# A change to a kernel

A Trainium2 kernel in raw Bass for eight cores. Each change is traced through the code before it is run; then its result is given, and at the end why.

## The inputs

From the reference program:

~~~python
D_MODEL = 2048
BATCH = 4
SEQ = 2048
DEPTH = 1
CHUNK = 64
HGRN_WIDTH = D_MODEL // 2
HGRN_HEAD_DIM = 128
HGRN_HEADS = HGRN_WIDTH // HGRN_HEAD_DIM
GMLP_WIDTH = D_MODEL // 2
GMLP_CHUNK = 128
GMLP_HEADS = 8
GMLP_HEAD_DIM = GMLP_WIDTH // GMLP_HEADS
D_FF = 4 * D_MODEL
PLE_DIM = 256
EPS = 1e-6
kernel_name = "hybrid_hgrn2_gmlp_gated_block"
def setup_inputs(seed: int = 0) -> dict:
    key = jax.random.key(seed)
    ks = jax.random.split(key, 24)
    f32 = jnp.float32
    n_in = 4 * HGRN_WIDTH + 2 * GMLP_WIDTH + 2 * D_MODEL
    def nrm(k, shape, fan_in):
        return jax.random.normal(k, shape, f32) * (fan_in ** -0.5)
    def gain(k, shape):
        return 1.0 + 0.02 * jax.random.normal(k, shape, f32)
    return {
        "x": jax.random.normal(ks[0], (BATCH, SEQ, D_MODEL), f32),
        "p": jax.random.normal(ks[1], (DEPTH, BATCH, SEQ, PLE_DIM), f32),
        "norm_mix": gain(ks[2], (DEPTH, D_MODEL)),
        "w_in": nrm(ks[3], (DEPTH, D_MODEL, n_in), D_MODEL),
        "lb_logits": 0.1 * jax.random.normal(ks[4], (DEPTH + 1, HGRN_WIDTH), f32),
        "hgrn_norm": gain(ks[5], (DEPTH, HGRN_HEAD_DIM)),
        "w_a_out": nrm(ks[6], (DEPTH, HGRN_WIDTH, D_MODEL), HGRN_WIDTH),
        "gmlp_ln_g": gain(ks[7], (DEPTH, GMLP_WIDTH)),
        "gmlp_ln_b": 0.02 * jax.random.normal(ks[8], (DEPTH, GMLP_WIDTH), f32),
        "w_spatial": nrm(ks[9], (DEPTH, GMLP_HEADS, GMLP_CHUNK, GMLP_CHUNK), GMLP_CHUNK),
        "b_spatial": gain(ks[10], (DEPTH, GMLP_HEADS, GMLP_CHUNK)),
        "w_b_out": nrm(ks[11], (DEPTH, GMLP_WIDTH, D_MODEL), GMLP_WIDTH),
        "w_o": nrm(ks[12], (DEPTH, D_MODEL, D_MODEL), D_MODEL),
        "norm_ffn": gain(ks[13], (DEPTH, D_MODEL)),
        "w_ff1": nrm(ks[14], (DEPTH, D_MODEL, D_FF), D_MODEL),
        "w_ff2": nrm(ks[15], (DEPTH, D_FF, D_MODEL), D_FF),
        "norm_ple": gain(ks[16], (DEPTH, D_MODEL)),
        "w_ple_gate": nrm(ks[17], (DEPTH, D_MODEL, D_MODEL), D_MODEL),
        "w_ple_proj": nrm(ks[18], (DEPTH, PLE_DIM, D_MODEL), PLE_DIM),
        "norm_final": gain(ks[19], (D_MODEL,)),
    }
~~~

## The kernel

This version passes the check below. Parts that the changes do not touch are left out, as marked.

~~~python
from contextlib import ExitStack
import numpy as np
import concourse.bass as bass
import concourse.mybir as mybir
from concourse.bass_utils import run_bass_kernel_spmd
F32 = mybir.dt.float32
BF16 = mybir.dt.bfloat16
AF = mybir.ActivationFunctionType
ALU = mybir.AluOpType
D = 2048
T = 1024
NH = 8
# ... lines 13 to 15 left out
C_GMIX, C_GFFN, C_GPLE, C_GFIN, C_L0, C_L1, C_HN, C_LNG, C_LNB, C_ID, C_MASK, NCV = 0, 16, 32, 48, 64, 72, 80, 81, 89, 97, 225, 353
# ... lines 17 to 63 left out
LOADS = load_order()
LOAD_AT = {what: i for i, (what, blk, n) in enumerate(LOADS)}
def pack_weights(ws):
    blks = weight_blocks()
    out = np.zeros((len(blks), 128, BLK), np.float32)
    for i, (name, r0, K, cols) in enumerate(blks):
        kc = K // 128
        if name == "w_ab":
            c0, ncl = cols[0]
# ... lines 73 to 82 left out
class Signal:
    def __init__(self, nc, marks, name, step=1):
        self.sem = nc.alloc_semaphore(name=name)
        self.step, self.value = step, 0
        self.marks = marks.setdefault(name, {})
    def on(self, *event):
        self.value += self.step
        self.marks[event] = self.value
        return self.sem, self.step
    def also(self, *event):
        self.marks[event] = self.value
    def after(self, *event):
        return self.sem, self.marks.get(event, 1)
def mixer_order():
    out = [("V", 1, i) for i in range(8)] + [("V", 0, i) for i in range(8)] + [("V", 2, i) for i in range(8)]
    values = [(i + j, a) for i in (0, 4) for a in range(2) for j in range(4)]
    for X in range(10):
        a, b = X - 2, X - 1
        for k in range(8):
# ... lines 102 to 105 left out
            if k == 4:
# ... lines 107 to 112 left out
                if 0 <= a < NH:
                    out.append(("onorm", a))
                if X < NH:
                    out.append(("logf", X))
            if 0 <= b < NH:
                out += [[], [], [], [], [], [], [("tk", b)], [("tkp", b)]][k]
            if X < NH:
                out.append([("fp", X, 0), ("fp", X, 1), ("f", X, 0), ("f", X, 1), ("q", X, 0), ("q", X, 1), ("g", X, 0),
                            ("g", X, 1)][k])
                if X == 5 and k < 7:
                    out += [("V", 3, k)] if k < 6 else [("V", 3, 6), ("V", 3, 7)]
            else:
                g = 8 * (X - 8) + k
# ... lines 126 to 139 stand in the diff
    nc = bass.Bass("TRN2", target_bir_lowering=False)
    xT_d = nc.dram_tensor("xT", [D, T], F32, kind="ExternalInput").ap()
    xpT_d = nc.dram_tensor("xpT", [D, T], F32, kind="ExternalInput").ap()
    pT_d = nc.dram_tensor("pT", [256, T], F32, kind="ExternalInput").ap()
    wb_d = nc.dram_tensor("wb", [NBLK, 128, BLK], F32, kind="ExternalInput").ap()
# ... lines 145 to 151 stand in the diff
    RP = es.enter_context(nc.sbuf_tensor("RP", [128, 16384], BF16))
    RQ = es.enter_context(nc.sbuf_tensor("RQ", [128, 16384], BF16))
    RW = es.enter_context(nc.sbuf_tensor("RW", [128, NSLOT * BLK], BF16))
    RC = es.enter_context(nc.sbuf_tensor("RC", [128, 3712], F32))
    PS = [es.enter_context(nc.psum_tensor(f"ps{i}", [128, 512], F32)) for i in range(8)]
    PE = Signal(nc, marks, "pe_done")
    ACT = Signal(nc, marks, "act_done")
    DVE = Signal(nc, marks, "dve_done")
    POOL = Signal(nc, marks, "pool_done")
    CVL = Signal(nc, marks, "cv_loaded", 16)
    WL = [Signal(nc, marks, f"w_loaded{s}", 16) for s in range(NSLOT)]
    UL = [Signal(nc, marks, f"u_loaded{p}", 16) for p in range(4)]
    U2L = [Signal(nc, marks, f"u2_loaded{p}", 16) for p in range(2)]
    XL = [Signal(nc, marks, f"x_loaded{i}", 16) for i in range(9)]
    XPL = [Signal(nc, marks, f"xp_loaded{i}", 16) for i in range(8)]
    BSPL = Signal(nc, marks, "bsp_loaded", 16)
# ... lines 168 to 174 stand in the diff
    def c3(ap, t=1024):
        return ap.rearrange("p (c t) -> p c t", t=t)
    XT = c3(RX[:, :])
    HT = c3(RH[:, :])
    RPv = c3(RP[:, :])
    RQv = c3(RQ[:, :])
    WS = [RW[:, s * BLK:(s + 1) * BLK] for s in range(NSLOT)]
    CV = RC[:, 0:NCV]
    RSTD = RC[:, 360:1384]
    RSTDH = [RSTD[:, 0:512], RSTD[:, 512:1024]]
    SQ = [RC[:, 1384 + i * 256:1384 + (i + 1) * 256].bitcast(BF16) for i in range(2)]
    ACC = RC[:, 1896:2920]
    RSTDP = [RC[:, 1896:2408], RC[:, 3200:3712]]
    RSTDPT = RC[:, 3136:3144]
    RMASK = RC[:, 2408:2920].bitcast(BF16)
    ONESB = RC[:, 2920:2984].bitcast(BF16)
    IDB = RC[:, 2984:3048].bitcast(BF16)
# ... lines 192 to 195 left out
    MISC = RC[:, 3192:3200]
    EPSC = MISC[:, 1:2]
    MHALF = MISC[:, 2:3]
    MASKF = CV[:, C_MASK:C_MASK + 128]
    def half(hf):
        return slice(hf * 512, (hf + 1) * 512)
    XPIECES = [(0, 1), (1, 2)] + [(c, c + 2) for c in range(2, 16, 2)]
    def piece_of(c):
        return next(i for i, (c0, c1) in enumerate(XPIECES) if c0 <= c < c1)
    def rxf(at, n=1024):
        return RX[:, at:at + n]
    def rxb(at, n=1024):
        return RX[:, at:at + n // 2].bitcast(BF16)
    VP = c3(rxb(0, 4096))
# ... lines 210 to 214 left out
    KPTOK = rxb(8704)
    KT = [rxb(9216), rxb(9728)]
    QT = [rxb(10240), rxb(10752)]
    ZG = [rxb(11264), rxb(11776)]
    KTOK = rxb(12288)
    ATS = rxb(12800)
    TB = [rxb(13312 + 64 * i, 128) for i in range(8)]
# ... lines 222 to 225 left out
    VM = c3(RQ[:, 0:8192])
    OZ = c3(RQ[:, 0:8192])
    UU = c3(RQ[:, 8192:16384])
    UR = [RQ[:, i * 1024:(i + 1) * 1024].bitcast(F32) for i in range(8)]
    BT = ACC
    TMPS = [RP[:, i * 1024:(i + 1) * 1024].bitcast(F32) for i in range(2)]
    WSP = RP[:, 2048:3072]
    wsp3 = WSP.rearrange("p (h t) -> p h t", t=128)
    GVT = [RP[:, 4096 + i * 2048:4096 + (i + 1) * 2048].bitcast(F32) for i in range(2)] + [rxf(5120), rxf(2048)]
    VTG = c3(RP[:, 8192:16384])
    TMPA = [[RX[:, at + i * 512:at + (i + 1) * 512] for i in range(4)] for at in (14336, 7168)]
    PTB = c3(RP[:, 0:2048])
# ... lines 238 to 247 stand in the diff
        out = {("u", n, hf): k if k < 8 else (k - 6) % 4 for k, (n, hf) in enumerate(UG)}
        p, small = 10, 0
        for st in ORDER:
            if st[0] in ("V", "fp", "f", "q", "g", "v", "bt"):
                out[st] = p % 4
                p += 1
            elif st[0] in ("tkp", "tk", "spre", "attn", "kv") or st[0] == "sp" and st[1] < 2:
                out[st] = 4 + small % 2
                small += 1
            elif st[0] == "sp":
# ... lines 258 to 261 left out
    BANK = banks()
    V_LOAD = [("V", 0), ("V", 1), ("V", 0), ("V", 2)]
    def frees(st):
        at = LOAD_AT
# ... lines 266 to 279 left out
    def loaded(*what):
        j = LOAD_AT[what]
        return WL[j % NSLOT].after("w", j)
    def slot(*what):
        return WS[LOAD_AT[what] % NSLOT]
    def pe_program(e):
        freed = {}
        def take(bank):
            if bank in freed:
                sig, event = freed[bank]
                e.wait_ge(*sig.after(*event))
        def group(out, w3, cs, src, ts, kc=16):
            for c in range(kc):
                ins = e.matmul(out, w3[:, c, cs], src[:, c, ts], start=c == 0, stop=c == kc - 1)
            return ins
        def total(tag, at, halves=(0, 1)):
            for hf in halves:
                take(at + hf)
                e.wait_ge(*DVE.after("acc", tag, 15, hf))
                e.matmul(PS[at + hf][:, :], ONESB, SQ[hf], start=True, stop=True).then_inc(*PE.on("total", tag, hf))
                freed[at + hf] = (ACT, ("rstd_ln", tag, hf))
        e.wait_ge(*DVE.after("consts"))
        for c in range(16):
# ... lines 303 to 305 left out
            w3 = c3(slot("u", c // 8), 512)
            for n, hf in UG[:8]:
                ins = e.matmul(PS[BANK["u", n, hf]][:, :], w3[:, c % 8, n * 128:(n + 1) * 128], RPv[:, c, half(hf)],
# ... lines 309 to 315 left out
        for n, hf in UG[8:]:
# ... lines 317 to 320 left out
            w3 = c3(slot("u", n // 2), 256)
            for c in range(16):
                if (n, hf) == (4, 0) and c % 8 == 0:
                    e.wait_ge(*U2L[c // 8].after("w"))
                ins = e.matmul(PS[bank][:, :], w3[:, c, (n % 2) * 128:(n % 2 + 1) * 128], RPv[:, c, half(hf)],
# ... lines 326 to 330 left out
        def spatial(h, g4, bank):
# ... lines 332 to 334 left out
            for ii in range(4):
                i = g4 * 4 + ii
                ins = e.matmul(PS[bank][:, ii * 128:(ii + 1) * 128], VTG[:, i, h * 128:(h + 1) * 128], wsp3[:, h, :],
# ... lines 338 to 340 left out
        for st in ORDER:
            kind, h = st[0], st[1]
            bank = BANK.get(st)
            if kind == "V":
                grp, i = st[1], st[2]
                if grp == 2 and i == 2:
                    total("xp", 6)
                    take(4)
                    for k in range(8):
                        ins = e.matmul(PS[4][:, k:k + 1], SQ[k // 4][:, (k % 4) * 128:(k % 4 + 1) * 128], ONESB[:, 0:1], start=True,
# ... lines 351 to 359 left out
                for c in range(16):
# ... lines 361 to 364 left out
                    ins = e.matmul(PS[bank][:, :], src[:, c, i * 128:(i + 1) * 128], wide[c // 8][:, c % 8, :],
# ... lines 366 to 368 left out
            elif kind in ("fp", "f", "q", "g"):
# ... lines 370 to 374 left out
                w3 = c3(slot("g", h)[:, 0:2048], 128) if kind == "g" else c3(slot("fq", h), 256)
# ... lines 376 to 379 left out
            elif kind == "v":
# ... lines 381 to 386 left out
                for c in range(16):
                    ins = e.matmul(PS[bank][:, :], HT[:, c, i * 128:(i + 1) * 128], wide[c // 8][:, c % 8, :],
# ... lines 389 to 391 left out
            elif kind in ("tkp", "tk"):
# ... lines 393 to 396 left out
                for i in range(8 if kind == "tkp" else 7):
                    ins = e.transpose(ptb[:, i * 128:(i + 1) * 128], from_[:, i * 128:(i + 1) * 128], IDB)
                ins.then_inc(*PE.on(*st))
                freed[bank] = (ACT, st)
            elif kind == "spre":
# ... lines 402 to 404 left out
                for i in range(8):
                    ins = e.matmul(PS[bank][:, 0:128], KPTOK[:, i * 128:(i + 1) * 128], VP[:, h % 4, i * 128:(i + 1) * 128],
# ... lines 407 to 409 left out
            elif kind == "attn":
                take(bank)
                e.wait_ge(*DVE.after("qt", h))
                for ii in range(4):
                    ts = slice((4 * st[2] + ii) * 128, (4 * st[2] + ii + 1) * 128)
                    ins = e.matmul(PS[bank][:, ii * 128:(ii + 1) * 128], KT[h % 2][:, ts], QT[h % 2][:, ts], start=True, stop=True)
                ins.then_inc(*PE.on(*st))
                freed[bank] = (DVE, st)
            elif kind == "kv":
                take(bank)
                e.wait_ge(*ACT.after("tk", h))
                for ii in range(4 if st[2] == 0 else 3):
                    ts = slice((4 * st[2] + ii) * 128, (4 * st[2] + ii + 1) * 128)
                    ins = e.matmul(PS[bank][:, ii * 128:(ii + 1) * 128], KTOK[:, ts], VM[:, h, ts], start=True, stop=True)
                ins.then_inc(*PE.on(*st))
                freed[bank] = (DVE, st)
            elif kind == "intra":
# ... lines 427 to 429 left out
                for ii in range(4):
                    ts = slice((4 * j + ii) * 128, (4 * j + ii + 1) * 128)
                    ins = e.matmul(PS[6 + j][:, ii * 128:(ii + 1) * 128], VM[:, h, ts], ATS[:, ts], start=ii == 0, stop=False)
                ins.then_inc(*PE.on(*st))
                freed[6 + j] = (DVE, ("onorm", h, j))
            elif kind == "inter":
                j = st[2]
                for ii in range(4):
                    i = 4 * j + ii
                    e.wait_ge(*POOL.after("t", h, i))
                    ins = e.matmul(PS[6 + j][:, ii * 128:(ii + 1) * 128], TB[i], QT[h % 2][:, i * 128:(i + 1) * 128],
                                   start=False, stop=ii == 3)
                ins.then_inc(*PE.on(*st))
            elif kind == "on":
                for hf in range(2):
                    take(4 + hf)
                    e.wait_ge(*ACT.after("sqo", h, hf))
                    e.matmul(PS[4 + hf][:, :], ONESB, SQ[hf], start=True, stop=True).then_inc(*PE.on("on", h, hf))
                    freed[4 + hf] = (ACT, ("oln", h, hf))
            elif kind == "bt":
                take(bank)
                e.wait_ge(*DVE.after("wmask"))
                e.matmul(PS[bank][:, :], ONESB, WSP[:, h * 512:(h + 1) * 512], start=True, stop=True).then_inc(*PE.on(*st))
                freed[bank] = (DVE, st)
            elif kind == "sp":
                spatial(h, 0, bank)
            for j in frees(st):
                PE.also("w_free", j)
        def gate(n, hf, k):
            bank = ((2 * n + hf) % 2) * 4 + 2 * k
            take(bank)
            group(PS[bank][:, :], c3(slot("mg", n), 256), slice(k * 128, (k + 1) * 128), HT, half(hf)).then_inc(
                *PE.on("gb" if k else "ga", n, hf))
            freed[bank] = (ACT, ("sgb" if k else "sga", n, hf))
        def branch(n, hf, k):
            bank = ((2 * n + hf) % 2) * 4 + 2 * k + 1
            take(bank)
# ... lines 467 to 480 stand in the diff
        gate(1, 0, 0)
        gate(1, 0, 1)
        for h in range(4, 8):
# ... lines 484 to 489 stand in the diff
            for hf in range(2):
# ... lines 491 to 506 stand in the diff
            turn += 1
            return ((turn - 1) % 3) * 2
        def project(tag, of, src, src_done, total_of, empties):
            for n in range(16):
                w3 = c3(slot(*of, n // 2), 256)
                if n % 2 == 0:
                    e.wait_ge(*loaded(*of, n // 2))
                b = pair4()
                for hf in range(2):
                    t = 2 * n + hf
                    if total_of and t == 1:
                        total(total_of, 6)
                    take(b + hf)
                    for c in range(16):
                        if n == 0:
                            e.wait_ge(*src_done[0].after(*src_done[1], c, hf))
                        ins = e.matmul(PS[b + hf][:, :], w3[:, c, (n % 2) * 128:(n % 2 + 1) * 128], src[:, c, half(hf)],
                                       start=c == 0, stop=c == 15)
                    ins.then_inc(*PE.on(tag, n, hf))
                    freed[b + hf] = (empties[0], (empties[1], tag, n, hf))
                if n % 2:
                    PE.also("w_free", LOAD_AT[(*of, n // 2)])
        project("wo", ("wo",), RPv, (DVE, ("m",)), None, (DVE, "xadd"))
        for q in range(4):
# ... lines 531 to 561 stand in the diff
        def square(tag, n, hf):
            if n:
                if n >= 2:
                    e.wait_ge(*DVE.after("acc", tag, n - 1, hf))
                elif tag in LAST_TOTAL:
                    e.wait_ge(*PE.after(*LAST_TOTAL[tag], hf))
            elif tag in LAST_TOTAL:
                e.wait_ge(*PE.after(*LAST_TOTAL[tag], hf))
            e.activation(out=SQ[hf] if n else ACC[:, half(hf)], in_=XT[:, n, half(hf)], func=AF.Square,
                         scale=D ** -0.5).then_inc(*ACT.on("sq", tag, n, hf))
        def rstd(tag, at, to, users=(), halves=(0, 1)):
            for hf in halves:
                e.wait_ge(*PE.after("total", tag, hf))
                if users:
                    e.wait_ge(*DVE.after(*users, hf))
                e.activation(out=to[hf], in_=PS[at + hf][:, :], func=AF.Ln, bias=EPSC).then_inc(*ACT.on("rstd_ln", tag, hf))
            for hf in halves:
                e.wait_ge(*ACT.after("rstd_ln", tag, hf))
                e.activation(out=to[hf], in_=to[hf], func=AF.Exp, scale=-0.5).then_inc(*ACT.on("rstd", tag, hf))
        for c in range(16):
            e.wait_ge(*XL[piece_of(c)].after("x"))
# ... lines 583 to 587 left out
        for n, hf in UG[:4]:
            raw_u(n, hf)
        rstd("x", 0, RSTDH)
        for n, hf in UG[4:8]:
            raw_u(n, hf)
        for n, hf in U_TURN:
# ... lines 594 to 596 left out
        for st in ORDER:
            kind, h = st[0], st[1]
            ps = PS[BANK[st]][:, :] if st in BANK else None
            if kind == "V":
                grp, i = st[1], st[2]
                to = (VM[:, 0:4, :], VM[:, 4:8, :], VP, VP)[grp][:, :, i * 128:(i + 1) * 128]
                if grp == 2 and i == 0:
                    rstd("xp", 6, RSTDP)
                    e.wait_ge(*PE.after("totalt"))
                    e.activation(out=RSTDPT, in_=PS[4][:, 0:8], func=AF.Ln, bias=EPSC).then_inc(*ACT.on("rstdt_ln"))
                    e.wait_ge(*ACT.after("rstdt_ln"))
                    e.activation(out=RSTDPT, in_=RSTDPT, func=AF.Exp, scale=-0.5).then_inc(*ACT.on("rstdt"))
# ... lines 609 to 613 left out
                e.activation(out=to, in_=ps.rearrange("p (h d) -> p h d", d=128), func=AF.Copy,
                             scale=RSTDPT[:, i:i + 1] if grp >= 2 else 1.0).then_inc(*ACT.on(*st))
# ... lines 616 to 696 left out
            elif kind == "v":
# ... lines 698 to 701 left out
                if i >= 4:
                    e.wait_ge(*DVE.after("vn", i - 4))
# ... lines 704 to 708 left out
        for n in range(16):
            for hf in range(2):
                g = (2 * n + hf) % 2
                b0 = g * 4
                for k, name in ((0, "a"), (1, "b")):
# ... lines 714 to 716 left out
                    e.activation(out=TMPA[n == 1][2 * g + k], in_=PS[b0 + 2 * k][:, :], func=AF.Sigmoid).then_inc(
                        *ACT.on("sg" + name, n, hf))
        def after_add(tag, gcol):
            for n in range(16):
                for hf in range(2):
                    e.wait_ge(*DVE.after("xadd", tag, n, hf))
                    square(tag, n, hf)
                    e.activation(out=HT[:, n, half(hf)], in_=XT[:, n, half(hf)], func=AF.Copy,
                                 scale=CV[:, gcol + n:gcol + n + 1]).then_inc(*ACT.on("ht", tag, n, hf))
# ... lines 726 to 728 left out
        for q in range(4):
            H1 = RPv if q % 2 == 0 else RQv
            b_of = project_bank(1 + 2 * q)
            if q >= 2:
                e.wait_ge(*PE.after(("f2", q - 2), 15, 1))
            elif q == 0:
                e.wait_ge(*PE.after("wo", 15, 1))
            for n in range(16):
                for hf in range(2):
                    pb = PS[b_of(n) + hf][:, :]
                    e.wait_ge(*PE.after(("f1", q), n, hf))
                    e.activation(out=pb, in_=pb, func=AF.Relu).then_inc(*ACT.on("relu", q, n, hf))
                    e.wait_ge(*DVE.after("hr", q, n, hf))
                    e.activation(out=H1[:, n, half(hf)], in_=pb, func=AF.Square).then_inc(*ACT.on("h1", ("f1", q), n, hf))
                    ACT.also("h1s", q, n, hf)
            if q == 3:
# ... lines 745 to 763 stand in the diff
        e.memset(EPSC, EPS).then_inc(*DVE.on("epsc"))
        e.memset(MHALF, -0.5).then_inc(*DVE.on("mhalf"))
        e.memset(ONESB, 1.0).then_inc(*DVE.on("ones"))
        e.wait_ge(*CVL.after("cv"))
        e.tensor_copy(out=IDB, in_=CV[:, C_ID:C_ID + 128]).then_inc(*DVE.on("consts"))
        e.tensor_tensor(out=LBM1, in0=CV[:, C_L0:C_L0 + 8], in1=CV[:, C_L1:C_L1 + 8], op=ALU.subtract).then_inc(*DVE.on("lbd"))
        e.wait_ge(*ACT.after("lb"))
        e.tensor_scalar(out=OML, in0=LB, scalar1=-1.0, scalar2=1.0, op0=ALU.mult, op1=ALU.add).then_inc(*DVE.on("oml"))
        e.tensor_scalar(out=LBM1, in0=LB, scalar1=-1.0, scalar2=None, op0=ALU.add).then_inc(*DVE.on("lbm1"))
        def accumulate(tag, n, hf):
            acc = ACC[:, half(hf)]
            e.wait_ge(*ACT.after("sq", tag, n, hf))
            if n >= 2:
                e.wait_ge(*DVE.after("acc", tag, n - 1, hf))
            e.tensor_tensor(out=SQ[hf] if n == 15 else acc, in0=acc, in1=SQ[hf], op=ALU.add).then_inc(
                *DVE.on("acc", tag, n, hf))
        def rstd(tag):
            for hf in range(2):
                e.wait_ge(*ACT.after("rstd", tag, hf))
        for c in range(16):
            e.wait_ge(*XL[piece_of(c)].after("x"))
            e.tensor_scalar(out=RPv[:, c, :], in0=XT[:, c, :], scalar1=CV[:, C_GMIX + c:C_GMIX + c + 1], scalar2=None,
                            op0=ALU.mult).then_inc(*DVE.on("raw", c))
# ... lines 787 to 789 left out
        for hf in range(2):
            accumulate("x", 15, hf)
        def normalise(dst, tag, c, hf):
            e.scalar_tensor_tensor(out=dst[:, c, half(hf)], in0=XT[:, c, half(hf)], scalar=CV[:, C_GMIX + c:C_GMIX + c + 1],
                                   in1=RSTD[:, half(hf)], op0=ALU.mult, op1=ALU.mult).then_inc(*DVE.on(tag, c, hf))
        def u_scale(n, hf):
            if n < 4:
                at = UR[2 * n + hf]
                e.wait_ge(*ACT.after("ur", n, hf))
            else:
                at = PS[BANK["u", n, hf]][:, :]
                e.wait_ge(*PE.after("u", n, hf))
            e.tensor_tensor(out=at, in0=at, in1=RSTD[:, half(hf)], op=ALU.mult).then_inc(*DVE.on("um", n, hf))
        rstd("x")
        for hf in range(2):
# ... lines 805 to 824 left out
        for hf in range(2):
# ... lines 826 to 834 left out
        def spatial(h, g4, bank):
            tmp = TMPS[h % 2]
            bt = BT[:, h * 128:h * 128 + 1]
# ... lines 838 to 850 left out
        for st in ORDER:
# ... lines 852 to 937 left out
            elif kind == "vst":
                i = st[1]
                gv, sv = GVT[i % 4], STATS[i % 2]
                if i >= 2:
                    e.wait_ge(*DVE.after("vn", i - 2))
# ... lines 943 to 947 left out
            elif kind == "vn":
# ... lines 949 to 951 left out
                e.tensor_scalar(out=VTG[:, i, :], in0=gv, scalar1=sv[:, 16:17], scalar2=sv[:, 18:19], op0=ALU.subtract,
                                op1=ALU.mult).then_inc(*DVE.on("vn", i))
# ... lines 954 to 956 left out
            elif kind == "bt":
                e.wait_ge(*PE.after(*st))
                e.wait_ge(*BSPL.after("bsp"))
                for k in range(4):
                    bt = BT[:, (4 * h + k) * 128:(4 * h + k + 1) * 128]
                    e.scalar_tensor_tensor(out=bt, in0=ps[:, k * 128:(k + 1) * 128],
                                           scalar=CV[:, C_LNB + 4 * h + k:C_LNB + 4 * h + k + 1], in1=bt, op0=ALU.mult,
                                           op1=ALU.add).then_inc(*DVE.on(*st))
# ... lines 965 to 968 left out
        def merge(n, hf):
# ... lines 970 to 974 left out
            e.tensor_tensor(out=ta, in0=ta, in1=PS[b0 + 1][:, :], op=ALU.mult).then_inc(*DVE.on("ma", n, hf))
            e.wait_ge(*ACT.after("sgb", n, hf))
            e.wait_ge(*PE.after("yb", n, hf))
            e.tensor_tensor(out=tb, in0=tb, in1=PS[b0 + 3][:, :], op=ALU.mult).then_inc(*DVE.on("mb", n, hf))
            e.wait_ge(*DVE.after("mb", n, hf))
            e.tensor_tensor(out=RPv[:, n, half(hf)], in0=ta, in1=tb, op=ALU.add).then_inc(*DVE.on("m", n, hf))
        for n in range(16):
            merge(n, 0)
            merge(n, 1)
        e.wait_ge(*DVE.after("m", 15, 1))
        e.memset(MISC[:, 0:1], 0.0).then_inc(*DVE.on("fence4"))
# ... lines 986 to 993 stand in the diff
                        e.wait_ge(*last_of(n, hf))
                    e.tensor_tensor(out=XT[:, n, half(hf)], in0=XT[:, n, half(hf)], in1=PS[b_of(n) + hf][:, :],
                                    op=ALU.add).then_inc(*DVE.on("xadd", tag, n, hf))
                    if tag in ("wo", ("f2", 3)) and n >= 2:
                        accumulate(tag, n - 1, hf)
            if tag in ("wo", ("f2", 3)):
                for hf in range(2):
                    accumulate(tag, 15, hf)
        xadd("wo", 0, None)
        before = "wo"
        for q in range(4):
            b_of = project_bank(1 + 2 * q)
            if q == 0:
                rstd("wo")
            for n in range(16):
                for hf in range(2):
                    pb = PS[b_of(n) + hf][:, :]
                    e.wait_ge(*ACT.after("relu", q, n, hf))
                    e.tensor_tensor(out=pb, in0=pb, in1=RSTD[:, half(hf)], op=ALU.mult).then_inc(*DVE.on("hr", q, n, hf))
            if q == 0:
# ... lines 1014 to 1054 stand in the diff
                e.wait_ge(*PE.after("w_free", j - NSLOT))
            what, blk, n = LOADS[j]
# ... lines 1057 to 1064 stand in the diff
            cols = slice(p * 2048, (p + 1) * 2048)
            e.dma_start(out=WS[2][:, cols], in_=wb_d[2][:, cols]).then_inc(*U2L[p].on("w"))
        load(3)
        for j in range(4, 8):
            load(j)
        nxt = 8
        for st in ORDER:
            kind, h = st[0], st[1]
# ... lines 1073 to 1075 left out
            if kind == "kv":
                for i in range(4 * st[2], 4 * st[2] + 4):
# ... lines 1078 to 1082 left out
                    e.tensor_scalar(out=TB[i], in0=UF[i % 3], scalar1=WD[:, i:i + 1], scalar2=1.0, op0=ALU.mult,
                                    op1=ALU.mult).then_inc(*POOL.on("t", h, i))
            if kind == "vst":
                sv = STATS[h % 2]
                e.wait_ge(*DVE.after("vstat", h))
                e.tensor_tensor(out=sv[:, 18:19], in0=sv[:, 17:18], in1=EPSC, op=ALU.add).then_inc(*POOL.on("veps", h))
# ... lines 1089 to 1093 left out
        for j in range(nxt, len(LOADS)):
            if j == LOAD_AT["f2", 3, 0]:
                e.wait_ge(*PE.after(("f2", 2), 15, 1))
                e.dma_start(out=PTB, in_=pT_d.rearrange("(c p) t -> p c t", p=128)).then_inc(*PTL.on("pt"))
            load(j)
            if j == LOAD_AT["f2", 3, 2]:
                e.dma_start(out=c3(WPP, 2048), in_=c3(wb_d[132], 2048)).then_inc(*PPL.on("w"))
            if j in (LOAD_AT["f2", 3, 4], LOAD_AT["f2", 3, 6]):
                k = (j - LOAD_AT["f2", 3, 4]) // 2
                e.dma_start(out=c3(PG[k], 2048), in_=c3(wb_d[137 + k], 2048)).then_inc(*PGL[k].on("w"))
        e.wait_ge(*PE.after(("f2", 3), 15, 1))
        for k in (2, 3):
            e.dma_start(out=c3(PG[k], 2048), in_=c3(wb_d[137 + k], 2048)).then_inc(*PGL[k].on("w"))
    def sp_program(e):
        e.dma_start(out=CV, in_=cv_d).then_inc(*CVL.on("cv"))
# ... lines 1109 to 1133 stand in the diff
    block.gpsimd(pool_program)
    block.sync(sp_program)
    es.close()
    return nc
def build_program():
    marks = {}
    emit(marks)
    return emit(marks)
def make_in_maps(inputs):
    f = lambda a: np.ascontiguousarray(np.asarray(a, dtype=np.float32))
# ... lines 1144 to 1164 left out
    s_ = np.arange(128)[:, None]
    t_ = np.arange(128)[None, :]
    cv[:, C_MASK:C_MASK + 128] = (s_ <= t_).astype(np.float32)
    bsprow = np.ascontiguousarray(f(inputs["b_spatial"])[0].reshape(1, 1024))
    wspT = np.ascontiguousarray(f(inputs["w_spatial"])[0].transpose(2, 0, 1).reshape(128, 1024))
    maps = []
    for core in range(8):
        b, half = core // 2, core % 2
        xs = x[b, half * T:(half + 1) * T, :]
        xp = x[b, 0:T, :] if half == 1 else np.zeros((T, D), np.float32)
        maps.append({
            "xT": np.ascontiguousarray(xs.T), "xpT": np.ascontiguousarray(xp.T),
            "pT": np.ascontiguousarray(p[b, half * T:(half + 1) * T, :].T),
# ... lines 1178 to 1183 stand in the diff
    if "nc" not in _NC_CACHE:
        _NC_CACHE["nc"] = build_program()
    res = run_bass_kernel_spmd(_NC_CACHE["nc"], maps, core_ids=list(range(8)))
# ... lines 1187 to 1191 stand in the diff
~~~

## The check

Each version is built for the chip and then run in the instruction-level simulator with its race detector on. The run must end, and the outputs must be finite and agree with the reference within bounds. A version can fail by a data race, a semaphore race, a deadlock, NaN or inf, wrong values, a read of memory that it has not written, or a refusal by the build. The simulator fills memory that was never written with NaN and refuses most reads of bytes that still belong to an earlier tile.

## Change 1, to the kernel above

~~~diff
--- before.py
+++ after.py
@@ -126,14 +126,14 @@
                 out.append(("v", *values[g]))
                 if g == 1:
                     out.append(("wmask", 0))
-                if g in (5, 6):
-                    out.append(("bt", g - 5))
+                if g in (2, 3):
+                    out.append(("bt", g - 2))
+                if g >= 2 and values[g - 2][1]:
+                    out.append(("vn", values[g - 2][0]))
                 if g and values[g - 1][1]:
                     out.append(("vst", values[g - 1][0]))
-                out += [("sp", h, 0) for h in {9: (0,), 10: (1,), 12: (2,), 13: (3, 4), 14: (5, 6), 15: (7,)}.get(g, ())]
-                if g and values[g - 1][1]:
-                    out.append(("vn", values[g - 1][0]))
-    out.append(("vst", 7))
+                out += [("sp", h, 0) for h in {10: (0,), 12: (1, 2), 13: (3, 4), 14: (5, 6), 15: (7,)}.get(g, ())]
+    out += [("vn", 6), ("vst", 7)]
     out.append(("vn", 7))
     return out
 def emit(marks):
@@ -145,7 +145,7 @@
     cv_d = nc.dram_tensor("cvec", [128, NCV], F32, kind="ExternalInput").ap()
     bsp_d = nc.dram_tensor("bsprow", [1, 1024], F32, kind="ExternalInput").ap()
     wsp_d = nc.dram_tensor("wspT", [128, 1024], F32, kind="ExternalInput").ap()
-    out_d = nc.dram_tensor("outT", [D, T], F32, kind="ExternalOutput").ap()
+    out_d = nc.dram_tensor("outT", [128, 16384], F32, kind="ExternalOutput").ap()
     es = ExitStack()
     RX = es.enter_context(nc.sbuf_tensor("RX", [128, 16384], F32))
     RH = es.enter_context(nc.sbuf_tensor("RH", [128, 16384], BF16))
@@ -168,7 +168,7 @@
     WSPL = Signal(nc, marks, "wsp_loaded", 16)
     PPL = Signal(nc, marks, "pp_loaded", 16)
     PGL = [Signal(nc, marks, f"pg_loaded{j}", 16) for j in range(4, 8)]
-    XRL = [Signal(nc, marks, f"xr_loaded{i}", 16) for i in range(5)]
+    XRL = [Signal(nc, marks, f"xr_loaded{i}", 16) for i in range(8)]
     PTL = Signal(nc, marks, "pt_loaded", 16)
     OUTL = Signal(nc, marks, "out_stored", 16)
     block = es.enter_context(nc.Block())
@@ -238,10 +238,15 @@
     WPP = RP[:, 4096:8192]
     wpp3 = c3(WPP, 2048)
     PG = [RP[:, 8192:12288], RP[:, 12288:16384], RQ[:, 0:4096], RQ[:, 4096:8192]]
-    FINISH = {19 + k: range(k * 4 // 3, (k + 1) * 4 // 3) for k in range(12)}
+    PARTS = [(0, 384), (384, 768), (768, 1024)]
+    LASTOUT = [(0, 4), (4, 8), (8, 12), (12, 14), (14, 16)]
+    OUTB = RQ[:, 8192:16384].bitcast(F32)
+    FINISH = {t: [(t - 19, 0)] for t in range(19, 32)}
+    FINISH.update({36: [(13, 0), (14, 0)], 37: [(15, 0), (0, 1)]})
+    FINISH.update({38 + k: [(c, 1) for c in range(1 + k * 3 // 2, 1 + (k + 1) * 3 // 2)] for k in range(10)})
     GT = [RP[:, 2048 + i * 1024:2048 + (i + 1) * 1024].bitcast(F32) for i in range(2)]
     ORDER = mixer_order()
-    LAST_TOTAL = {"xp": ("total", "x"), "wo": ("on", NH - 1), ("f2", 3): ("total", "wo"), "pg": ("total", ("f2", 3))}
+    LAST_TOTAL = {"xp": ("total", "x"), "wo": ("on", NH - 1), ("f2", 3): ("total", "wo")}
     UG = [(n, hf) for n in range(8) for hf in range(2)]
     U_TURN = [g for pair in zip(UG[8:], UG[4:8] + UG[:4]) for g in pair]
     def banks():
@@ -467,14 +472,12 @@
             w3 = c3(slot("mab", n)[:, k * 1024:(k + 1) * 1024], 128)
             group(PS[bank][:, :], w3, slice(0, 128), UU if k else OZ, half(hf), 8).then_inc(*PE.on("yb" if k else "ya", n, hf))
             freed[bank] = (DVE, ("mb" if k else "ma", n, hf))
-        def merged(n):
-            PE.also("w_free", LOAD_AT["mg", n])
-            PE.also("w_free", LOAD_AT["mab", n])
         e.wait_ge(*loaded("mg", 0))
         gate(0, 0, 0)
         gate(0, 0, 1)
         gate(0, 1, 0)
         gate(0, 1, 1)
+        PE.also("w_free", LOAD_AT["mg", 0])
         for h in range(4):
             spatial(h, 1, (1, 3, 5, 7)[h])
         e.wait_ge(*loaded("mg", 1))
@@ -484,6 +487,7 @@
             spatial(h, 1, (1, 3, 5, 7)[h - 4])
         gate(1, 1, 0)
         gate(1, 1, 1)
+        PE.also("w_free", LOAD_AT["mg", 1])
         e.wait_ge(*DVE.after("oz", 7, 1))
         for n in range(2):
             e.wait_ge(*loaded("mab", n))
@@ -491,16 +495,19 @@
                 branch(n, hf, 0)
                 e.wait_ge(*DVE.after("spm", 7, hf))
                 branch(n, hf, 1)
-            merged(n)
+            PE.also("w_free", LOAD_AT["mab", n])
         for n in range(2, 16):
             e.wait_ge(*loaded("mg", n))
-            e.wait_ge(*loaded("mab", n))
             for hf in range(2):
                 gate(n, hf, 0)
+                gate(n, hf, 1)
+                if hf == 0:
+                    e.wait_ge(*loaded("mab", n))
+                else:
+                    PE.also("w_free", LOAD_AT["mg", n])
                 branch(n, hf, 0)
-                gate(n, hf, 1)
                 branch(n, hf, 1)
-            merged(n)
+            PE.also("w_free", LOAD_AT["mab", n])
         turn = 0
         def pair4():
             nonlocal turn
@@ -531,31 +538,56 @@
             H1 = RPv if q % 2 == 0 else RQv
             project(("f1", q), ("f1", q), HT, (ACT, ("ht", "wo")), None if q else "wo", (ACT, "h1"))
             project(("f2", q), ("f2", q), H1, (ACT, ("h1s", q)), None, (DVE, "xadd"))
-        for hf in range(2):
+        def total_part(s, at):
+            w = PARTS[s][1] - PARTS[s][0]
+            take(at)
+            e.wait_ge(*DVE.after("accp", 15, s))
+            e.matmul(PS[at][:, 0:w], ONESB, SQ[s][:, 0:w], start=True, stop=True).then_inc(*PE.on("totalp", s))
+            freed[at] = (ACT, ("rstdp_ln", s))
+        def squares_of(n):
+            if n == 0:
+                take(6)
+            e.wait_ge(*ACT.after("sqp", n, 2))
+            e.matmul(PS[6][:, 0:256], ONESB, SQ[0][:, (n % 2) * 256:(n % 2 + 1) * 256], start=n == 0, stop=n == 15).then_inc(
+                *PE.on("sqp", n))
+        for s, (t0, t1) in enumerate(PARTS):
             for n in range(16):
                 j = n // 2
                 w3 = c3(slot("pg", j) if j < 4 else PG[j - 4], 256)
-                if hf == 0 and n % 2 == 0:
+                if s == 0 and n % 2 == 0:
                     e.wait_ge(*(loaded("pg", j) if j < 4 else PGL[j - 4].after("w")))
-                b = pair4()
+                b = pair4() if s < 2 else n % 6
+                pg = PS[b][:, 0:t1 - t0]
+                pp = PS[b + 1][:, 0:t1 - t0] if s < 2 else PS[b][:, 256:512]
+                if s == 2 and n == 0:
+                    for k in range(6):
+                        take(k)
                 take(b)
                 for c in range(16):
                     if n == 0:
-                        e.wait_ge(*ACT.after("ht", ("f2", 3), c, hf))
-                    ins = e.matmul(PS[b][:, :], w3[:, c, (n % 2) * 128:(n % 2 + 1) * 128], HT[:, c, half(hf)],
-                                   start=c == 0, stop=c == 15)
-                ins.then_inc(*PE.on("pg", n, hf))
-                freed[b] = (DVE, ("gt1", n, hf))
-                if (n, hf) == (0, 0):
+                        e.wait_ge(*(ACT.after("ht", ("f2", 3), c, s) if s < 2 else DVE.after("nht", c)))
+                    ins = e.matmul(pg, w3[:, c, (n % 2) * 128:(n % 2 + 1) * 128], HT[:, c, t0:t1], start=c == 0, stop=c == 15)
+                ins.then_inc(*PE.on("pg", n, s))
+                if (n, s) == (0, 0):
                     total(("f2", 3), 6)
                     e.wait_ge(*PPL.after("w"))
                     e.wait_ge(*PTL.after("pt"))
-                take(b + 1)
-                group(PS[b + 1][:, :], wpp3, slice(n * 128, (n + 1) * 128), PTB, half(hf), 2).then_inc(*PE.on("pp", n, hf))
-                freed[b + 1] = (DVE, ("gt2", n, hf))
-                if (n, hf) == (2, 1):
-                    total("pg", 6, (0,))
-        total("pg", 6, (1,))
+                if s < 2:
+                    freed[b] = (DVE, ("gt1", n, s))
+                    take(b + 1)
+                for k in range(2):
+                    ins = e.matmul(pp, wpp3[:, k, n * 128:(n + 1) * 128], PTB[:, k, t0:t1], start=k == 0, stop=k == 1)
+                ins.then_inc(*PE.on("pp", n, s))
+                freed[b + 1 if s < 2 else b] = (DVE, ("gt2", n, s))
+                if (n, s) == (1, 1):
+                    total_part(0, 6)
+                if s == 2:
+                    if n == 2:
+                        total_part(1, 7)
+                    if n >= 2:
+                        squares_of(n - 2)
+        squares_of(14)
+        squares_of(15)
     def act_program(e):
         e.wait_ge(*DVE.after("lbd"))
         e.activation(out=LB, in_=LBM1, func=AF.Sigmoid).then_inc(*ACT.on("lb"))
@@ -745,19 +777,39 @@
                 e.wait_ge(*PE.after(("f1", 3), 15, 1))
                 after_add(("f2", 3), C_GPLE)
         rstd(("f2", 3), 6, RSTDH, ("hr", 3, 15))
-        def sigmoid(t):
-            e.wait_ge(*DVE.after("gt1", t % 16, t // 16))
-            e.activation(out=GT[t % 2], in_=GT[t % 2], func=AF.Sigmoid).then_inc(*ACT.on("gts", t % 16, t // 16))
-        for hf in range(2):
-            for n in range(16):
-                t = 16 * hf + n
-                sigmoid(t)
-                e.wait_ge(*DVE.after("xadd", "pg", n, hf))
-                square("pg", n, hf)
-                if t == 17:
-                    rstd("pg", 6, RSTDH, ("gt1", 15), (0,))
+        def square_part(n, s):
+            t0, t1 = PARTS[s]
+            e.wait_ge(*DVE.after("xadd", "pg", n, s))
+            if s == 2:
+                to = SQ[0][:, (n % 2) * 256:(n % 2 + 1) * 256]
+                e.wait_ge(*(PE.after("sqp", n - 2) if n >= 2 else PE.after("totalp", 0)))
+            else:
+                to = SQ[s][:, 0:t1 - t0] if n else ACC[:, 512 * s:512 * s + t1 - t0]
+                e.wait_ge(*(DVE.after("accp", n - 1, s) if n >= 2 else PE.after("total", ("f2", 3), s)))
+            e.activation(out=to, in_=XT[:, n, t0:t1], func=AF.Square, scale=D ** -0.5).then_inc(*ACT.on("sqp", n, s))
+        def rstd_part(s):
+            t0, t1 = PARTS[s]
+            e.wait_ge(*(PE.after("totalp", s) if s < 2 else PE.after("sqp", 15)))
+            e.wait_ge(*(DVE.after("gt1", 15, s) if s < 2 else DVE.after("nht", 15)))
+            e.activation(out=RSTD[:, t0:t1], in_=PS[(6, 7, 6)[s]][:, 0:t1 - t0], func=AF.Ln, bias=EPSC).then_inc(
+                *ACT.on("rstdp_ln", s))
+            e.wait_ge(*ACT.after("rstdp_ln", s))
+            e.activation(out=RSTD[:, t0:t1], in_=RSTD[:, t0:t1], func=AF.Exp, scale=-0.5).then_inc(*ACT.on("rstdp", s))
+        for t in range(48):
+            n, s = t % 16, t // 16
+            gt = GT[t % 2][:, 0:PARTS[s][1] - PARTS[s][0]]
+            if s < 2:
+                e.wait_ge(*DVE.after("gt1", n, s))
+                e.activation(out=gt, in_=gt, func=AF.Sigmoid).then_inc(*ACT.on("gts", n, s))
+            else:
+                e.wait_ge(*PE.after("pg", n, s))
+                e.wait_ge(*DVE.after("xadd", "pg", (t - 2) % 16, (t - 2) // 16))
+                e.activation(out=gt, in_=PS[n % 6][:, 0:256], func=AF.Sigmoid).then_inc(*ACT.on("gts", n, s))
+            square_part(n, s)
+            if t in (17, 34):
+                rstd_part(0 if t == 17 else 1)
         e.activation(out=MISC[:, 3:4], in_=EPSC, func=AF.Ln).then_inc(*ACT.on("ln_table"))
-        rstd("pg", 6, RSTDH, ("gt1", 15), (1,))
+        rstd_part(2)
     def project_bank(k):
         return lambda n: ((16 * k + n) % 3) * 2
     def dve_program(e):
@@ -986,8 +1038,8 @@
         def xadd(tag, k, last_of):
             b_of = project_bank(k)
             for n in range(16):
-                if tag == "wo" and n in (0, 4, 8, 11, 14):
-                    e.wait_ge(*XRL[(0, 4, 8, 11, 14).index(n)].after("x"))
+                if tag == "wo" and n % 2 == 0:
+                    e.wait_ge(*XRL[n // 2].after("x"))
                 for hf in range(2):
                     e.wait_ge(*PE.after(tag, n, hf))
                     if tag != "wo":
@@ -1014,41 +1066,56 @@
                 e.wait_ge(*ACT.after("ht", "wo", 15, 1))
             xadd(("f2", q), 2 + 2 * q, lambda n, hf, at=before: DVE.after("xadd", at, n, hf))
             before = ("f2", q)
-        def finish(c, hf):
+        def finish(c, s):
+            t0, t1 = PARTS[s]
             if c == 0:
-                e.wait_ge(*ACT.after("rstd", "pg", hf))
-            e.scalar_tensor_tensor(out=XT[:, c, half(hf)], in0=XT[:, c, half(hf)], scalar=CV[:, C_GFIN + c:C_GFIN + c + 1],
-                                   in1=RSTD[:, half(hf)], op0=ALU.mult, op1=ALU.mult).then_inc(*DVE.on("fin", c, hf))
-        def gate(t):
-            n, hf = t % 16, t // 16
-            gt = GT[t % 2]
-            e.wait_ge(*PE.after("pg", n, hf))
-            if t >= 2:
-                e.wait_ge(*DVE.after("xadd", "pg", (t - 2) % 16, (t - 2) // 16))
-            e.tensor_tensor(out=gt, in0=PS[((16 * 9 + t) % 3) * 2][:, :], in1=RSTD[:, half(hf)], op=ALU.mult).then_inc(
-                *DVE.on("gt1", n, hf))
+                e.wait_ge(*ACT.after("rstdp", s))
+            e.scalar_tensor_tensor(out=XT[:, c, t0:t1] if s < 2 else OUTB[:, c * 256:(c + 1) * 256], in0=XT[:, c, t0:t1],
+                                   scalar=CV[:, C_GFIN + c:C_GFIN + c + 1], in1=RSTD[:, t0:t1], op0=ALU.mult,
+                                   op1=ALU.mult).then_inc(*DVE.on("fin", c, s))
+        def accumulate_part(n, s):
+            w = PARTS[s][1] - PARTS[s][0]
+            acc = ACC[:, 512 * s:512 * s + w]
+            e.wait_ge(*ACT.after("sqp", n, s))
+            if n >= 2:
+                e.wait_ge(*DVE.after("accp", n - 1, s))
+            e.tensor_tensor(out=SQ[s][:, 0:w] if n == 15 else acc, in0=acc, in1=SQ[s][:, 0:w], op=ALU.add).then_inc(
+                *DVE.on("accp", n, s))
         rstd(("f2", 3))
-        for t in range(32):
-            n, hf = t % 16, t // 16
-            gt = GT[t % 2]
-            gate(t)
-            if n >= 2:
-                accumulate("pg", n - 1, hf)
-            elif t == 16:
-                accumulate("pg", 15, 0)
-            for c in FINISH.get(t, ()):
-                finish(c, 0)
-            e.wait_ge(*ACT.after("gts", n, hf))
-            e.wait_ge(*PE.after("pp", n, hf))
-            e.tensor_tensor(out=gt, in0=gt, in1=PS[((16 * 9 + t) % 3) * 2 + 1][:, :], op=ALU.mult).then_inc(
-                *DVE.on("gt2", n, hf))
-            e.wait_ge(*DVE.after("gt2", n, hf))
-            e.wait_ge(*ACT.after("ht", ("f2", 3), n, hf))
-            e.tensor_tensor(out=XT[:, n, half(hf)], in0=XT[:, n, half(hf)], in1=gt, op=ALU.add).then_inc(
-                *DVE.on("xadd", "pg", n, hf))
-        accumulate("pg", 15, 1)
+        for t in range(48):
+            n, s = t % 16, t // 16
+            t0, t1 = PARTS[s]
+            w = t1 - t0
+            gt = GT[t % 2][:, 0:w]
+            b = ((16 * 9 + t) % 3) * 2
+            if s < 2:
+                e.wait_ge(*PE.after("pg", n, s))
+                if t >= 2:
+                    e.wait_ge(*DVE.after("xadd", "pg", (t - 2) % 16, (t - 2) // 16))
+                e.tensor_tensor(out=gt, in0=PS[b][:, 0:w], in1=RSTD[:, t0:t1], op=ALU.mult).then_inc(*DVE.on("gt1", n, s))
+            if s == 0:
+                e.wait_ge(*ACT.after("ht", ("f2", 3), n, 1))
+                e.scalar_tensor_tensor(out=HT[:, n, 768:1024], in0=XT[:, n, 768:1024], scalar=CV[:, C_GPLE + n:C_GPLE + n + 1],
+                                       in1=RSTD[:, 768:1024], op0=ALU.mult, op1=ALU.mult).then_inc(*DVE.on("nht", n))
+            if s < 2 and n >= 2:
+                accumulate_part(n - 1, s)
+            elif s and n == 0:
+                accumulate_part(15, s - 1)
+            if s < 2:
+                for c, k in FINISH.get(t, ()):
+                    finish(c, k)
+            e.wait_ge(*ACT.after("gts", n, s))
+            e.wait_ge(*PE.after("pp", n, s))
+            e.tensor_tensor(out=gt, in0=gt, in1=PS[b + 1][:, 0:w] if s < 2 else PS[n % 6][:, 256:512], op=ALU.mult).then_inc(
+                *DVE.on("gt2", n, s))
+            e.wait_ge(*DVE.after("gt2", n, s))
+            e.wait_ge(*ACT.after("ht", ("f2", 3), n, min(s, 1)))
+            e.tensor_tensor(out=XT[:, n, t0:t1], in0=XT[:, n, t0:t1], in1=gt, op=ALU.add).then_inc(*DVE.on("xadd", "pg", n, s))
+            if s == 2:
+                for c, k in FINISH.get(t, ()):
+                    finish(c, k)
         for c in range(16):
-            finish(c, 1)
+            finish(c, 2)
     def pool_program(e):
         def load(j):
             if j >= NSLOT:
@@ -1057,8 +1124,8 @@
             e.dma_start(out=c3(WS[j % NSLOT][:, 0:n], 2048), in_=c3(wb_d[blk][:, 0:n], 2048)).then_inc(*WL[j % NSLOT].on("w", j))
         for p in range(4):
             cols = slice((p % 2) * 2048, (p % 2 + 1) * 2048)
-            if p:
-                e.wait_ge(*XL[piece_of((0, 1, 4, 8)[p])].after("x"))
+            if p >= 2:
+                e.wait_ge(*XL[piece_of((2, 6)[p - 2])].after("x"))
             e.dma_start(out=WS[p // 2][:, cols], in_=wb_d[p // 2][:, cols]).then_inc(*UL[p].on("w"))
         e.wait_ge(*XL[piece_of(13)].after("x"))
         for p in range(2):
@@ -1109,25 +1176,28 @@
         xv = xT_d.rearrange("(c p) t -> p c t", p=128)
         xpv = xpT_d.rearrange("(c p) t -> p c t", p=128)
         for i, (c0, c1) in enumerate(XPIECES):
+            if i == 1:
+                e.wait_ge(*XL[0].after("x"))
             e.dma_start(out=XT[:, c0:c1, :], in_=xv[:, c0:c1, :]).then_inc(*XL[i].on("x"))
         for i in range(8):
             e.wait_ge(*DVE.after("norm", 2 * i + 1, 1))
             e.dma_start(out=XT[:, 2 * i:2 * i + 2, :], in_=xpv[:, 2 * i:2 * i + 2, :]).then_inc(*XPL[i].on("x"))
         e.wait_ge(*DVE.after("scanm", 7))
         e.dma_start(out=BT, in_=bass.AP(bsp_d.tensor, 0, [[0, 128], [1, 1024]])).then_inc(*BSPL.on("bsp"))
-        e.wait_ge(*DVE.after("m", 1, 1))
-        for g, (c0, c1) in enumerate([(0, 4), (4, 8), (8, 11), (11, 14), (14, 16)]):
-            if g == 4:
-                e.wait_ge(*DVE.after("fence4"))
-            e.dma_start(out=XT[:, c0:c1, :], in_=xv[:, c0:c1, :]).then_inc(*XRL[g].on("x"))
-        ov = out_d.rearrange("(c p) t -> p c t", p=128)
         for g in range(8):
-            e.wait_ge(*DVE.after("fin", 2 * g + 1, 0))
-            e.dma_start(out=ov[:, 2 * g:2 * g + 2, half(0)], in_=XT[:, 2 * g:2 * g + 2, half(0)]).then_inc(*OUTL.on("out", 0, g))
-        for c in range(16):
-            e.wait_ge(*DVE.after("fin", c, 1))
-            e.dma_start(out=ov[:, c, half(1)], in_=XT[:, c, half(1)]).then_inc(*OUTL.on("out", 1, c))
-        e.wait_ge(*OUTL.after("out", 1, 15))
+            e.wait_ge(*(DVE.after("m", 2 * g + 1, 1) if g < 7 else DVE.after("fence4")))
+            e.dma_start(out=XT[:, 2 * g:2 * g + 2, :], in_=xv[:, 2 * g:2 * g + 2, :]).then_inc(*XRL[g].on("x"))
+        for s in range(2):
+            t0, t1 = PARTS[s]
+            to = c3(out_d[:, 16 * t0:16 * t1], t1 - t0)
+            for g in range(8):
+                e.wait_ge(*DVE.after("fin", 2 * g + 1, s))
+                e.dma_start(out=to[:, 2 * g:2 * g + 2, :], in_=XT[:, 2 * g:2 * g + 2, t0:t1]).then_inc(*OUTL.on("out", s, g))
+        for c0, c1 in LASTOUT:
+            e.wait_ge(*DVE.after("fin", c1 - 1, 2))
+            e.dma_start(out=out_d[:, 12288 + c0 * 256:12288 + c1 * 256], in_=OUTB[:, c0 * 256:c1 * 256]).then_inc(
+                *OUTL.on("out", 2, c0))
+        e.wait_ge(*OUTL.after("out", 2, LASTOUT[-1][0]))
     block.tensor(pe_program)
     block.scalar(act_program)
     block.vector(dve_program)
@@ -1178,6 +1248,11 @@
             "wb": wb, "cvec": cv, "bsprow": bsprow, "wspT": wspT,
         })
     return maps
+def unpack_out(o):
+    rows = []
+    for t0, t1 in ((0, 384), (384, 768), (768, 1024)):
+        rows.append(o[:, 16 * t0:16 * t1].reshape(128, 16, t1 - t0).transpose(2, 1, 0).reshape(t1 - t0, D))
+    return np.concatenate(rows, axis=0)
 _NC_CACHE = {}
 def kernel(**inputs):
     maps = make_in_maps(inputs)
@@ -1187,5 +1262,5 @@
     out = np.empty((4, 2 * T, D), np.float32)
     for core in range(8):
         b, half = core // 2, core % 2
-        out[b, half * T:(half + 1) * T, :] = res.results[core]["outT"].T
+        out[b, half * T:(half + 1) * T, :] = unpack_out(np.asarray(res.results[core]["outT"]))
     return out
~~~

### Trace

1. Hunks in order.
- `mixer_order`: `bt` moves to g=2,3; `vn` comes two steps after its value and before `vst`; `sp` slots move (changes `BANK`).
- `out_d` becomes [128, 16384].
- `XRL` grows to 8 semaphores.
- New `PARTS`, `LASTOUT`, `OUTB` (RQ[8192:16384] as fp32), `FINISH` over t=19..47; `LAST_TOTAL["pg"]` goes.
- PE merge: `merged` splits into separate `w_free` marks; gates precede branches.
- PE tail: three token parts; part 2 packs `pg`/`pp` into bank n%6; `total_part`, `squares_of` on banks 6, 7.
- ACT tail: `square_part`, `rstd_part`, 48 trips.
- DVE `xadd`: waits `XRL[n//2]`.
- DVE tail: `nht`, `accumulate_part`, 48 trips.
- Pool: first loads wait on other `XL` pieces.
- SP: wait on `XL[0]`, eight reloads of XT, new stores.
- Host: `unpack_out`.

2. Order. `values` is (0,0)..(3,0),(0,1)..(3,1),(4,0)..(7,1) for g=0..15. `vst` 0..3 fall at g=5..8, `vn` 0..3 at g=6..9, and `sp` 0 at g=10 follows `vn` 3. `vst` 4,5,6 fall at g=13,14,15, `vn` 4,5 at g=14,15, then `vn 6, vst 7, vn 7`. Each `vn i-2` precedes `vst i`, which waits for it. ACT's `v` of i=4 at g=8 waits `vn 0`, which DVE issues at g=6; i=7 at g=11 waits `vn 3` of g=9. No cycle. The bodies of `spatial`, `vn` and the bank rule for `sp` ≥ 2 are left out.

3. `w_free` marks. `PE.also` records the count of the last incrementing PE group: `gate(n,1,1)` for mg, `branch(n,1,1)` for mab. These are the last readers of each slot. `loaded("mab", n)` precedes `branch(n,0,0)`. Earlier release only relaxes the pool's waits.

4. XT reload. Piece g covers RX floats 2048g..2048g+2047 and waits `m(2g+1,1)`. `TMPA[1]` at 7168..9215 serves only n==1, finished by `m(1,1)`. `TMPA[0]` at 14336..16383 is piece 7, held by `fence4`. `xadd` waits each piece at even n. The reloads wait for nothing later than `m` and `fence4`, so no cycle forms.

5. New regions. `OUTB` is 8192 bf16 = 4096 fp32 = 16×256, clear of `PG[2]`, `PG[3]` (RQ 0..8191). Its old reader is `f2` q=3 (H1=RQv), whose last group DVE awaited in `xadd`. The stores cover 0..6143, 6144..12287 and 12288..16383, matching `unpack_out`. `FINISH` gives (0..12,0) at t=19..31, (13,0),(14,0) at 36, (15,0),(0,1) at 37; k=0 gives c=1, k=1 gives 2,3, k=9 gives range(14,16). All 32 appear once.

6. `nht` writes HT[:, n, 768:1024] after `ACT ht(n,1)`, which wrote the half 512:1024; PE part 2 waits `nht c`. PE parts 0 and 1 read columns below 768, and part 1 waits `ht(c,1)`. RSTD[768:1024] is overwritten only after `DVE.after("nht", 15)`. RSTD[0:384] waits `gt1(15,0)`; `nht 15` reads other columns.

7. Banks for s<2. `turn` is 9×16=144 on entry, so PE's b=(t%3)*2 agrees with DVE's `((16*9+t)%3)*2`. Part 2 takes banks 0..5 at n=0. For trip n, ACT reads bank n%6 after `pg(n,2)`.

8. Does that read share a bank with a PE write? PE issues `pg` into `PS[b][:, 0:256]`, increments, and for s==2 goes straight to the two `pp` matmuls into `PS[b][:, 256:512]`; `take(b + 1)` sits under `if s < 2`. ACT runs
`e.wait_ge(*PE.after("pg", n, s))`,
`e.wait_ge(*DVE.after("xadd", "pg", (t - 2) % 16, (t - 2) // 16))`,
then Sigmoid on `PS[n % 6][:, 0:256]`. No direct wait on `pp(n,2)` exists, and PE's `pp` waits for nothing from ACT.

9. An indirect order? At t=32: `xadd(14,1)` implies `gts(14,1)` and `pp(14,1)`, all earlier on PE than `pg(0,2)`. ACT's previous `square_part(15,1)` waits `xadd(15,1)` and `accp(14,1)`, again earlier. So the ACT read of bank 0 and `pp(0,2)` into bank 0 are unordered. At t=39 (n=7, bank 1): ACT has seen `xadd(6,2)`, hence `pp(6,2)`, and `sqp 4`, issued after `pp(6,2)`; neither covers `pp(7,2)`. At t=47 (n=15, bank 3) it knows `sqp 12`, issued in trip 14. The gap stands on all 16 trips.

10. The bytes are disjoint, columns 0:256 against 256:512, but both span 128 partitions of one bank. The Trainium skill, PSUM — Partial Sum Buffer, states that a TensorE write and a ScalarE read on one bank × quadrant collide even at disjoint columns, and that guards go by bank. If ACT is already waiting when `pg` completes, its read starts just as `pp` begins. This is an unordered PSUM bank conflict, first at t=32. The `start=True` of `pp` clears bits only, after the `pg` group ends, so values are not altered by it. DVE's `gt2` read waits both `gts` and `pp` and is clean.

11. Bank 6 and 7. `total_part(0,6)` takes bank 6 from `rstd_ln(("f2",3),0)`; `squares_of(0)` takes it from `rstdp_ln 0`; `total_part(1,7)` takes bank 7 from `rstd_ln(("f2",3),1)`. `rstd_part(2)` reads after `sqp 15`, the group's last matmul. Deadlock test at t=17: PE waits `accp(15,0)`, which DVE issues at t=16 after `gt1(0,1)`; ACT `rstd_part(0)` follows. At t=34, PE n=2 waits `accp(15,1)` from DVE t=32, which needs ACT t=31 only. `finish(0,1)` at t=37 finds `rstdp 1` from t=34. No cycle.

12. SQ and ACC. SQ[0] halves are rewritten after `totalp 0` (n<2) or `sqp n-2`. For s<2, n=0 writes ACC[512s:] after `total(("f2",3), s)`, and n=1 writes SQ[s] after the same. `accumulate_part(1,s)` waits `sqp(1,s)`, which completes after the n=0 square on ACT's FIFO queue. GT at s=2 is rewritten after `xadd(t-2)`, its last reader.

13. `finish(c,s)` rewrites XT[c] after `rstdp s`, which follows every square of that part. `finish(13,0)` at t=36 touches columns 0:384, away from part 2. Each store waits `fin`; the last wait counts all 21 increments of `OUTL`, and no earlier wait uses it. The pool and SP start-up waits name single-DMA semaphores: `piece_of(2)`=2, `piece_of(6)`=4, `XL[0]`.

14. Weighing. One fault follows from printed lines: ACT's Sigmoid reads bank n%6 on `pg(n,2)` alone while PE writes `pp(n,2)` into the same bank. The missing order is present on every schedule, sixteen times. A detector that compares bytes only would find disjoint columns and let it through; that is the main doubt. The reordered mixer has left-out lines but shows no fault. The forecast is a PSUM bank conflict reported as a data race at t=32.

Verdict before the run: it fails with a data race (chance of passing: 30 in 100).

### Result

The version failed with a data race.

~~~text
PsumBankConflict: PSUM bank conflict (core 0): Activation READ(ps0) and the earlier PE WRITE(ps0) both use PSUM bank 0, partitions 0-31, and nothing orders them: the earlier instruction is PE instruction #9317 and engine Activation is only synchronized with PE instructions through #9315.
Prior Instruction I-10811 :  PE Matmult out=[dt.float32@ps0_set+256:[[512, 128], [1, 256]]] in=[dt.bfloat16@RP_set+1792:[[16384, 128], [1, 256]], dt.bfloat16@RP_set+6144:[[16384, 128], [1, 128]]] start_tensor_calc=False stop_tensor_calc=True tile_size=(128, 128) tile_position=(0, 0)  update:S[pe_done]++1
Current Instruction I-13063 : ACT Activation out=[dt.float32@RP_set+1024:[[8192, 128], [1, 256]]] in=[dt.float32@ps0_set:[[512, 128], [1, 256]], 0, 1, 0] func=ActivationFunctionType.Sigmoid  update:S[act_done]++1
~~~

## Trying a fix

Steps 8 to 10 found this: PE #9317 is the second pp(0,2) matmul, writing ps0+256; ACT's Sigmoid is ordered only through #9315, the last pg(0,2) matmul. It must wait for pp(n,2), the bank's last write before both readers. The DVE read already does.

~~~diff
--- before.py
+++ after.py
@@ -803,5 +803,5 @@
                 e.activation(out=gt, in_=gt, func=AF.Sigmoid).then_inc(*ACT.on("gts", n, s))
             else:
-                e.wait_ge(*PE.after("pg", n, s))
+                e.wait_ge(*PE.after("pp", n, s))
                 e.wait_ge(*DVE.after("xadd", "pg", (t - 2) % 16, (t - 2) // 16))
                 e.activation(out=gt, in_=PS[n % 6][:, 0:256], func=AF.Sigmoid).then_inc(*ACT.on("gts", n, s))
~~~

The pp(n,2) count is reached after both writes of bank n%6, and PE retakes that bank only after gt2(n,2), which waits for gts. PE issues pp without waiting for that trip's Sigmoid, and squares_of(n-2) needs only an earlier square, so no cycle forms. All sixteen trips are mended by the one line. No count or space changes. The remaining risk is a later fault in the new tail, or a wrong value, that the first stop hid. Chance of passing: 86 in 100.

The patched version passed the check.

The run confirms that the changed wait removes the reported conflict and that no second fault lay behind it in the simulator; the patched version was not run on a chip. It cures the fault: both writes into bank n%6 now precede the Sigmoid. It gives up the overlap of each third-part Sigmoid with its own trip's `pp` matmuls, and keeps the packed bank.

## Why change 1 failed

Two engines on one PSUM bank and quadrant must be ordered even at disjoint columns. The check reports by bank, and the Trainium skill, PSUM — Partial Sum Buffer, states the same for the chip. The kernel before the change kept `pp` in bank `b + 1`, away from any read of `pg`. By that page a chip is harmed too whenever the two overlap, with a collision error and wrong reads.

The trace in hindsight. Step 8 decided it, step 9 excluded indirect orders and step 10 placed the first conflict. Step 13 is inexact in one place: for s == 2 `finish` writes `OUTB` and not XT, as step 5 assumes, and nothing in the forecast rests on it. The doubt of step 14, a detector that compares bytes only, is settled: the message reports by bank and partitions. Step 2 rested in part on the left-out bodies of `spatial` and `vn` and the bank rule for `sp`; the patched version passes, so the simulator finds nothing there.

To carry over. When a change packs two matmul outputs into disjoint columns of one PSUM bank, check that each ScalarE or VectorE read of that bank is ordered against every matmul into the same bank and 32-partition quadrants, not only against the group whose columns it reads. Either the read waits for the matmul, or the matmul waits for the read.
